# A change to a kernel

A Trainium2 kernel in raw Bass. Each change is traced through the code before it is run; then its result is given, and at the end why.

## The inputs

From the reference program:

~~~python
D_MODEL = 1024
BATCH = 1
SEQ = 256
DEPTH = 2
ATTN_HEAD_DIM = 64
ATTN_HEADS = D_MODEL // 256
ATTN_V_DIM = 2 * ATTN_HEAD_DIM
ATTN_QK_WIDTH = ATTN_HEADS * 2 * ATTN_HEAD_DIM
ATTN_V_WIDTH = ATTN_HEADS * ATTN_V_DIM
Q_BLOCK = 128
ROPE_THETA = 10000.0
SSM_GROUP_CH = 16
SSM_GROUPS = D_MODEL // 32
SSM_WIDTH = SSM_GROUPS * SSM_GROUP_CH
SSM_STATE = 64
SSM_DT_MIN = 1e-3
SSM_DT_MAX = 1e-1
N_BRANCHES = 2
OFF_K = ATTN_QK_WIDTH
OFF_V = OFF_K + ATTN_QK_WIDTH
OFF_U = OFF_V + ATTN_V_WIDTH
OFF_G = OFF_U + SSM_WIDTH
IN_WIDTH = OFF_G + N_BRANCHES * D_MODEL
D_FF = 256 * ((8 * D_MODEL // 3 + 255) // 256)
N_EXPERTS = 8
TOP_K = 2
MOE_BLOCK = 256
RMS_EPS = 1e-6
kernel_name = "hybrid_diffattn_s5_moe_encoder"
_drawn_inputs = setup_inputs
def setup_inputs(seed: int = 0) -> dict:
    key = jax.random.key(seed)
    ks = iter(jax.random.split(key, 40))
    f32 = jnp.float32
    n_dense = (DEPTH + 1) // 2
    n_moe = DEPTH // 2
    def nrm(shape, scale):
        return jax.random.normal(next(ks), shape, f32) * scale
    def gain(shape):
        return 1.0 + nrm(shape, 0.02)
    ssm_p = (DEPTH, 2, SSM_GROUPS, SSM_STATE)
    n_idx = jnp.arange(SSM_STATE, dtype=f32)
    return {
        "x": nrm((BATCH, SEQ, D_MODEL), 1.0),
        "norm_mix": gain((DEPTH, D_MODEL)),
        "w_in": nrm((DEPTH, D_MODEL, IN_WIDTH), D_MODEL ** -0.5),
        "attn_lambda": nrm((DEPTH, 4, ATTN_HEAD_DIM), 0.1),
        "attn_subln": gain((DEPTH, ATTN_V_DIM)),
        "ssm_lam_re": -0.5 + nrm(ssm_p, 0.01),
        "ssm_lam_im": math.pi * n_idx + nrm(ssm_p, 0.01),
        "ssm_log_dt": jax.random.uniform(next(ks), (DEPTH, 2, SSM_GROUPS), f32,
                                         math.log(SSM_DT_MIN), math.log(SSM_DT_MAX)),
        "ssm_b_re": nrm((DEPTH, 2, SSM_GROUPS, SSM_STATE, SSM_GROUP_CH), (2 * SSM_GROUP_CH) ** -0.5),
        "ssm_b_im": nrm((DEPTH, 2, SSM_GROUPS, SSM_STATE, SSM_GROUP_CH), (2 * SSM_GROUP_CH) ** -0.5),
        "ssm_c_re": nrm((DEPTH, 2, SSM_GROUPS, SSM_GROUP_CH, SSM_STATE), (2 * SSM_STATE) ** -0.5),
        "ssm_c_im": nrm((DEPTH, 2, SSM_GROUPS, SSM_GROUP_CH, SSM_STATE), (2 * SSM_STATE) ** -0.5),
        "ssm_d": nrm((DEPTH, SSM_WIDTH), 1.0),
        "w_glu": nrm((DEPTH, SSM_WIDTH, SSM_WIDTH), SSM_WIDTH ** -0.5),
        "w_branch": nrm((DEPTH, N_BRANCHES, ATTN_V_WIDTH, D_MODEL), ATTN_V_WIDTH ** -0.5),
        "w_out": nrm((DEPTH, D_MODEL, D_MODEL), D_MODEL ** -0.5),
        "norm_ffn": gain((DEPTH, D_MODEL)),
        "ffn_w1": nrm((n_dense, D_MODEL, D_FF), D_MODEL ** -0.5),
        "ffn_w3": nrm((n_dense, D_MODEL, D_FF), D_MODEL ** -0.5),
        "ffn_w2": nrm((n_dense, D_FF, D_MODEL), D_FF ** -0.5),
        "moe_router": nrm((n_moe, D_MODEL, N_EXPERTS), D_MODEL ** -0.5),
        "moe_w1": nrm((n_moe, N_EXPERTS, D_MODEL, D_FF), D_MODEL ** -0.5),
        "moe_w3": nrm((n_moe, N_EXPERTS, D_MODEL, D_FF), D_MODEL ** -0.5),
        "moe_w2": nrm((n_moe, N_EXPERTS, D_FF, D_MODEL), D_FF ** -0.5),
        "norm_final": gain((D_MODEL,)),
    }
def setup_inputs(seed=0):
    import zlib
    import numpy as np
    out = dict(_drawn_inputs(seed))
    spreads = {}
    factors = {}
    for name, (base, spread) in spreads.items():
        noise = np.random.default_rng([zlib.crc32(name.encode()), seed]).standard_normal(out[name].shape)
        drawn = base * np.exp(spread * noise) if base else spread * noise
        out[name] = __import__('jax').numpy.asarray(drawn.astype(out[name].dtype))
    for name, factor in factors.items():
        out[name] = (out[name] * factor).astype(out[name].dtype)
    return out
~~~

## The kernel

This version passes the check below. Parts that the changes do not touch are left out, as marked.

~~~python
import math
import concourse.bass as bass
from concourse import mybir
from contextlib import ExitStack
P = 128
SEQ, D = 256, 1024
TH = SEQ // P
KD = D // P
HEADS, HD = 4, 64
WA = HEADS * 2 * HD
NGATE = 2
IN_WIDTH = 4 * WA + NGATE * D
D_FF = 2816
NE = 8
MAXB = NE + 3
PAIRS, GC, NS = 16, 16, 64
EPS = 1e-6
TW = 2048
RAWS, SPLITS = 11, 3
FC = 256
NCH = D_FF // FC
MIX_TILES, FFN_TILES = 25, 3 * NCH
T_FFN0 = MIX_TILES
T_MIX1 = T_FFN0 + FFN_TILES
T_MOE = T_MIX1 + MIX_TILES
T_MIX = (0, T_MIX1)
# ... lines 27 to 38 stand in the diff
        names += [(l, "x", g) for g in range(4)] + [(l, "ct", g) for g in range(4)]
        names += [(l, "u", g) for g in range(2)] + [(l, "q", t) for t in range(2)] + [(l, "k", t) for t in range(2)]
        names += [(l, "b", g) for g in range(8)] + [(l, "cb", 0)]
# ... lines 42 to 49 left out
    return {name: n for n, name in enumerate(names)}
TURN = mixer_turns()
AT_ORDER = {name: n for n, name in enumerate(
# ... lines 53 to 60 stand in the diff
    def step(self, ins):
        ins.then_inc(self.sem, 1)
        self.n += 1
        self.eng.wait_ge(self.sem, self.n if self.turn is None else self.turn * self.per + self.n)
    def loop(self, turn, per):
        self.turn, self.per, self.start = turn, per, self.n
    def end(self, trips=None):
        assert self.n - self.start == self.per, (self.n - self.start, self.per)
        self.turn = None
        if trips is not None:
            self.n = self.start + trips * self.per
def build(nc, x, norm_mix, w_in, attn_lambda, attn_subln, ssm_lam_re, ssm_lam_im, ssm_log_dt, ssm_b_re, ssm_b_im,
          ssm_c_re, ssm_c_im, ssm_d, w_glu, w_branch, w_out, norm_ffn, ffn_w1, ffn_w3, ffn_w2, moe_router,
          moe_w1, moe_w3, moe_w2, norm_final, consts, out):
    f32, f32r, i32, u32 = mybir.dt.float32, mybir.dt.float32r, mybir.dt.int32, mybir.dt.uint32
    ACT, ALU, AX = mybir.ActivationFunctionType, mybir.AluOpType, mybir.AxisListType
    MUL, ADD, SUB = ALU.mult, ALU.add, ALU.subtract
    ctx = ExitStack()
    with ctx:
        def sb(name, shape, dt=f32):
            return ctx.enter_context(nc.sbuf_tensor(name, shape, dt))
        def sem(name):
            return ctx.enter_context(nc.semaphore(name))
        raw = sb("raw", [P, RAWS, TW])
        hi = sb("hi", [P, SPLITS, TW], f32r)
        lo = sb("lo", [P, SPLITS, TW], f32r)
        at_hi = sb("at_hi", [P, KD, SEQ], f32r)
        at_lo = sb("at_lo", [P, KD, SEQ], f32r)
        ht_hi = sb("ht_hi", [P, 2, SEQ], f32r)
        ht_lo = sb("ht_lo", [P, 2, SEQ], f32r)
        xres = sb("xres", [P, TH, D])
        gates = sb("gates", [P, TH, NGATE, D])
        qk = sb("qk", [P, 2, TH, WA])
        vreg = sb("vreg", [P, TH, WA])
        ureg = sb("ureg", [P, TH, WA])
        areg = sb("areg", [P, TH, WA])
        cst = sb("cst", [P, C_END])
# ... lines 98 to 104 stand in the diff
        gflat = gates[:, :, :, :].rearrange("p t g d -> p (t g d)")
        ssm = raw[:, 3:RAWS, :].rearrange("p s w -> p (s w)")
        def area(start, size):
            return ssm[:, start:start + size]
        bbt = area(0, 4096).rearrange("p (d r b c) -> p d r b c", d=2, r=2, b=8)
        cblk = area(4096, 4096).rearrange("p (k r d q g h) -> p k r d q g h", k=2, r=2, d=2, q=PAIRS, g=2)
# ... lines 111 to 129 left out
        banks = [ctx.enter_context(nc.psum_tensor(f"bank{i}", [P, 512], f32)) for i in range(8)]
        PJ, PY, PV, TR = banks[0:2], banks[2:4], banks[4:6], banks[6:8]
        raw_full = [sem(f"raw_full{i}") for i in range(RAWS)]
        hi_ready, lo_ready, tile_used = sem("hi_ready"), sem("lo_ready"), sem("tile_used")
# ... lines 134 to 151 left out
        zs_ready, zs_used, states_ready, y_done = sem("zs_ready"), sem("zs_used"), sem("states_ready"), sem("y_done")
        max_ready, exp_ready, w_ready, wt_tr, wt_ready = sem("max_ready"), sem("exp_ready"), sem("w_ready"), sem("wt_tr"), sem("wt_ready")
        o_ready, avar_ready, aroot_ready, a_ready = sem("o_ready"), sem("avar_ready"), sem("aroot_ready"), sem("a_ready")
        s_ready, tg_ready, s2_ready, gate_ready, m_ready, x_added = (sem("s_ready"), sem("tg_ready"), sem("s2_ready"),
                                                                     sem("gate_ready"), sem("m_ready"), sem("x_added"))
        qk_t_ready, u_ready, lam_ready, lam_exp = sem("qk_t_ready"), sem("u_ready"), sem("lam_ready"), sem("lam_exp")
        h_full, g_ready, h_done, ht_tr, ht_hi_ready, ht_lo_ready = (sem("h_full"), sem("g_ready"), sem("h_done"), sem("ht_tr"),
                                                                    sem("ht_hi_ready"), sem("ht_lo_ready"))
        ffn_done = sem("ffn_done")
        sel_ready, pos_full, routed, final_ready, stored = (sem("sel_ready"), sem("pos_full"), sem("routed"),
# ... lines 162 to 167 stand in the diff
        def raw_slot(t):
            return t % 3
# ... lines 170 to 176 stand in the diff
            first = min(i for i in range(FFN_TILES) if moe_slot(i) == s)
            return turn * (32 * FFN_TILES // RAWS) + 32 * (base + (j - first) // RAWS + 1)
        SS, VAR, RT, RI, MX, NB, RS, RR, C1 = 0, 2, 4, 6, 8, 10, 12, 14, 16
# ... lines 180 to 195 left out
        u_flat = ureg[:, :, :].rearrange("p t c -> p (t c)")
# ... lines 197 to 201 left out
        v_flat = vreg[:, :, :].rearrange("p t c -> p (t c)")
# ... lines 203 to 215 left out
        def wait_turn(eng, name):
            eng.wait_ge(tr_full, TURN[name] + 1)
            return TR[TURN[name] % 2]
        def use(l, i):
            return PJ_PER_LAYER * l + i
        def pj_read(l, i):
# ... lines 222 to 228 stand in the diff
        r_best = piece(336, 16).rearrange("p (t e) -> p t e", t=2)
        r_index = piece(352, 16).rearrange("p (t e) -> p t e", t=2).bitcast(u32)
        r_indexf = piece(368, 4).rearrange("p (t e) -> p t e", t=2)
        r_diff, r_exp, r_g = piece(372, 2), piece(374, 2), piece(376, 2)
        r_hot = piece(384, 32).rearrange("p (i t e) -> p i t e", i=2, t=2)
        sel = piece(416, 16).rearrange("p (t e) -> p t e", t=2)
# ... lines 235 to 248 stand in the diff
            sp.dma_start(xres[:, :, :], x[0, :, :].rearrange("(p t) d -> p t d", t=TH)).then_inc(loads, 16)
            sp.dma_start(cst[:, :], consts).then_inc(loads, 16)
            def load(slot, parts):
                for dst, src in parts:
                    sp.dma_start(dst, src).then_inc(raw_full[slot], 16)
            def split_k(slot, w, k0, c0, n):
                kk = TW // n
                dst = raw[:, slot, :].rearrange("p (k c) -> p k c", c=n)
                src = w[k0 * P:(k0 + kk) * P, c0:c0 + n].rearrange("(k p) c -> p k c", p=P)
                return [(dst[:, h * kk // 2:(h + 1) * kk // 2, :], src[:, h * kk // 2:(h + 1) * kk // 2, :]) for h in range(2)]
            def ffn_parts(slot, kind, c, w1, w3, w2):
                if kind == "c":
                    return split_k(slot, w2, c * FC // P, 0, D)
                k0 = 0 if kind == "a" else KD // 2
                dst = raw[:, slot, :].rearrange("p (k w c) -> p k w c", w=2, c=FC)
                return [(dst[:, :, i, :],
                         w[k0 * P:(k0 + 4) * P, c * FC:(c + 1) * FC].rearrange("(k p) c -> p k c", p=P))
                        for i, w in enumerate((w1, w3))]
            def static_tile(t, parts):
                slot = raw_slot(t)
# ... lines 269 to 274 stand in the diff
                    for kh in range(2):
# ... lines 276 to 281 stand in the diff
                for n in range(2):
# ... lines 283 to 288 stand in the diff
                static_tile(T_FFN0 + i, lambda s: ffn_parts(s, kind, 0, f1, f3, f2))
            with sp.Fori(0, NCH - 1) as c:
                for i, (kind, ahead) in enumerate((("a", 1), ("b", 1), ("c", 0))):
                    slot = raw_slot(T_FFN0 + 2 + i)
                    sp.wait_ge(lo_ready, 3 * c + (T_FFN0 + 2 + i - 2))
                    if kind == "c":
                        dst = raw[:, slot, :].rearrange("p (f c) -> p f c", c=D)
                        for f in range(2):
                            sp.dma_start(dst[:, f, :], f2[bass.ds(c * FC + f * P, P), :]).then_inc(raw_full[slot], 16)
                    else:
                        k0 = 0 if kind == "a" else 4
                        dst = raw[:, slot, :].rearrange("p (k w c) -> p k w c", w=2, c=FC)
                        for j, w in enumerate((f1, f3)):
                            src = w[k0 * P:(k0 + 4) * P, bass.ds(c * FC + FC, FC)].rearrange("(k p) c -> p k c", p=P)
# ... lines 303 to 322 stand in the diff
        @block.tensor
        def _(pe):
            def mm(o, a, b, start, stop):
                return pe.matmul(o, a, b, start=start, stop=stop)
            def three(o, a_hi, a_lo, b_hi, b_lo, start, stop):
                mm(o, a_hi, b_hi, start, False)
                mm(o, a_hi, b_lo, False, False)
                return mm(o, a_lo, b_hi, False, stop)
# ... lines 331 to 335 left out
            def transposes(name, sources):
                bank = open_turn(name)
                for i, src in enumerate(sources):
                    rows = src.shape[0]
                    last = pe.transpose(bank[:, i * rows:(i + 1) * rows], src, ident[0:rows, 0:rows])
                last.then_inc(tr_full, 1)
            def proj(t, l, i, k0, first, last):
                pe.wait_ge(lo_ready, t + 1)
                s = t % SPLITS
                for th in range(TH):
                    if first and i == PJ_PER_LAYER - 1:
                        pe.wait_ge(x_added, 8 * l + th + 1)
# ... lines 348 to 557 left out
            mm(bank[:, 16:24], ones, sel[:, 0, :], True, False)
            mm(bank[:, 16:24], ones, sel[:, 1, :], False, True).then_inc(tr_full, 1)
            def gather():
                for k in range(KD):
                    for th in range(TH):
# ... lines 563 to 622 stand in the diff
            def split(t, full_sem, full, src, slot, after=True):
                act.wait_ge(full_sem, full)
# ... lines 625 to 630 stand in the diff
            def at_part(l, kind, g, k0, kn, c0, scale=1.0):
                bank = wait_turn(act, (l, kind, g))
                act.activation(at_hi[:, k0:k0 + kn, c0:c0 + P], bank[:, 0:kn * P].rearrange("p (k c) -> p k c", k=kn),
                               ACT.Copy, scale=scale).then_inc(at_hi_ready, 1)
# ... lines 635 to 642 left out
            def evac(name, dst, bank_cols=512):
                bank = wait_turn(act, name)
                act.activation(dst, bank[:, 0:bank_cols], ACT.Copy).then_inc(tr_free[TURN[name] % 2], 1)
            def from_pj(l, i, tile, dst, func, scale=1.0, view=None, sig=None):
                for th in range(TH):
                    if th == 0:
                        act.wait_ge(pj0_full, use(l, i) + 1)
                    else:
                        act.wait_ge(tile_used, tile + 1)
                    src = PJ[th][:, :] if view is None else view(PJ[th][:, :])
                    act.activation(dst(th), src, func, scale=scale).then_inc(pj_free[th], 1)
            def probs_of(l, j):
                act.wait_ge(max_ready, 8 * l + j + 1)
                for c in range(2):
                    m = act.activation(probs[:, c, :], TR[TURN[(l, f"sc{c}", j)] % 2][:, 0:SEQ], ACT.Exp, bias=col(NB + c),
                                       scale=HD ** -0.5, accum_out=col(RS + c))
# ... lines 659 to 687 left out
            def mixer(l):
# ... lines 689 to 738 left out
                act.wait_ge(y_done, PAIRS * (l + 1))
                for th in range(TH):
                    act.activation(s_act[:, th, :], PY[th][:, :], ACT.Gelu).then_inc(s_ready, 1)
# ... lines 742 to 746 left out
                act.wait_ge(tile_used, t + 19)
                for th in range(TH):
                    at_part(l, "s2", th, 4, 4, th * P, scale=0.5)
                split_static(t + 21)
                split_static(t + 22)
                act.wait_ge(tile_used, t + 21)
                for g in range(4):
# ... lines 754 to 762 stand in the diff
                    at_part(l, "h", g, 4 * (g % 2), 4, (g // 2) * P)
                load_gain(norm_mix[1, :] if l == 0 else norm_final)
            def evac_heads(l, kind, th, dst):
                bank = wait_turn(act, (l, kind, th))
                act.activation(dst[:, :, th * P:(th + 1) * P], bank[:, :].rearrange("p (h s) -> p h s", h=HEADS),
                               ACT.Copy).then_inc(tr_free[TURN[(l, kind, th)] % 2], 1)
# ... lines 769 to 786 left out
            act.activation(row(R_sh), row(R_red), ACT.Sin, scale=0.5).then_inc(act_par, 1)
            mixer(0)
            def silu2(full0, used1):
                for th in range(TH):
                    act.wait_ge(h_full if th == 0 else tile_used, full0 if th == 0 else used1)
                    act.activation(v_flat[:, th * FC:(th + 1) * FC], PJ[th][:, 0:FC], ACT.Silu).then_inc(g_ready, 1)
            def hidden_hi(n, cols):
                act.wait_ge(ht_tr, n)
                act.activation(ht_hi[:, :, 0:cols], TR[0][:, 0:2 * cols].rearrange("p (f s) -> p f s", f=2),
                               ACT.Copy).then_inc(ht_hi_ready, 1)
# ... lines 797 to 814 left out
            act.wait_ge(x_added, 8)
# ... lines 816 to 819 left out
            act.activation(r_exp, r_diff, ACT.Exp).then_inc(gate_exp, 1)
            def gathered(n):
                act.wait_ge(xe_full, n)
# ... lines 823 to 856 stand in the diff
            own = Order(dve, dve_own)
            tt, ts, stt = dve.tensor_tensor, dve.tensor_scalar, dve.scalar_tensor_tensor
# ... lines 859 to 864 stand in the diff
                bank = TR[TURN[(l, kind, g)] % 2]
                dve.wait_ge(at_hi_ready, at_count(l, kind, g))
                src = bank[:, 0:kn * P].rearrange("p (k c) -> p k c", k=kn)
                dst, first = at_lo[:, k0:k0 + kn, c0:c0 + P], at_hi[:, k0:k0 + kn, c0:c0 + P].bitcast(f32)
                if scale is None:
                    tt(dst, src, first, SUB).then_inc(at_lo_ready, 1)
                else:
                    stt(dst, src, scale, first, MUL, SUB).then_inc(at_lo_ready, 1)
            def norm(stage, done):
                dve.wait_ge(sq_ready, stage + 1)
                ts(col(VAR, 2), col(SS, 2), 1.0 / D, EPS, MUL, ADD).then_inc(var_ready, 1)
# ... lines 876 to 878 left out
                for th in range(TH):
                    stt(xn[:, th, :], xres[:, th, :], col(RI + th), gain, MUL, MUL).then_inc(done, 1)
            def rotary(l, i, tile, dst):
                cos_t, sin_t = (cst[:, c:c + 128].rearrange("p (t c) -> p t c", t=2) for c in (C_COS, C_SIN))
                for th in range(TH):
                    if th == 0:
                        dve.wait_ge(pj0_full, use(l, i) + 1)
                    else:
                        dve.wait_ge(tile_used, tile + 1)
# ... lines 888 to 949 left out
            def mixer(l):
# ... lines 951 to 978 left out
                ts(col(AV, 8), col(AS, 8), 1.0 / P, EPS, MUL, ADD).then_inc(avar_ready, 1)
# ... lines 980 to 995 left out
                for th in range(TH):
                    dve.wait_ge(pj_free[th], pj_read(l, 10))
                    stt(s_gated[:, th, :], s_gated[:, th, :], 1.0, s_act[:, th, :], ADD, MUL).then_inc(s2_ready, 1)
# ... lines 999 to 1003 left out
                gated(l, 12, t + 20, 1, 1)
                for g in range(4):
                    at_part(l, "m", g, 4 * (g % 2), 4, (g // 2) * P, scale=0.5)
# ... lines 1007 to 1015 stand in the diff
                    at_part(l, "h", g, 4 * (g % 2), 4, (g // 2) * P)
            TWO_PI_A = 6.28125
            TWO_PI_B = round((2 * math.pi - TWO_PI_A) * 2 ** 20) / 2 ** 20
# ... lines 1019 to 1036 left out
            dve.tensor_reduce(col(LSUM, 4), lamp, AX.X, ADD).then_inc(lam_ready, 1)
# ... lines 1038 to 1075 left out
            def hidden_lo(n, cols):
                dve.wait_ge(ht_hi_ready, n)
                tt(ht_lo[:, :, 0:cols], TR[0][:, 0:2 * cols].rearrange("p (f s) -> p f s", f=2),
                   ht_hi[:, :, 0:cols].bitcast(f32), SUB).then_inc(ht_lo_ready, 1)
# ... lines 1080 to 1110 left out
            tt(r_diff, r_best[:, :, 1], r_best[:, :, 0], SUB).then_inc(sel_early, 1)
# ... lines 1112 to 1125 left out
            own.step(tt(cols[:, 1, :, 0:NE], r_hot[:, 0, :, :], r_hot[:, 1, :, :], ADD))
            bank = wait_turn(dve, "pos")
            pos = bank[:, 0:16].rearrange("p (t e) -> p t e", t=2)
            own.step(stt(r_pos, pos, 1.0, sel, ADD, MUL))
            own.step(ts(cols[:, 0, :, 0:NE], r_pos, -1.0, None, ADD))
# ... lines 1131 to 1142 stand in the diff
                own.step(ts(cols[:, 0, :, NE + k], cols[:, 0, :, NE + k], -1000.0, None, ADD))
# ... lines 1144 to 1156 stand in the diff
                for g in range(2):
                    m = tt(at_lo[:, 4 * g:4 * g + 4, 0:P], banks[4 + g][:, :].rearrange("p (k c) -> p k c", k=4),
# ... lines 1159 to 1201 stand in the diff
            dve.reciprocal(col(RI, 2), col(RT, 2)).then_inc(inv_ready, 1)
            dve.wait_ge(inv_ready, 1)
            dve.wait_ge(gain_in, 80)
            for th in range(TH):
                stt(xn[:, th, :], xres[:, th, :], col(RI + th), gain, MUL, MUL).then_inc(final_ready, 1)
        @block.gpsimd
        def _(pool):
# ... lines 1209 to 1298 left out
            def turn_forward(l, q):
# ... lines 1300 to 1307 left out
                for r, op in enumerate((SUB, ADD)):
                    for d in range(2):
                        dst = xs[:, r, 0, 1:P + 1] if d == 0 else xs[:, r, 1, P - 1::-1]
# ... lines 1311 to 1348 left out
    half = HD // 2
# ... lines 1350 to 1370 left out
~~~

## The check

Each version is built for the chip and then run in the instruction-level simulator with its race detector on. The run must end, and the outputs must be finite and agree with the reference within bounds. A version can fail by a data race, a semaphore race, a deadlock, NaN or inf, wrong values, a read of memory that it has not written, or a refusal by the build. The simulator fills memory that was never written with NaN and refuses most reads of bytes that still belong to an earlier tile.

## Change 1, to the kernel above

~~~diff
--- before.py
+++ after.py
@@ -27,12 +27,6 @@
 C_ID, C_TRI, C_ONE, C_IOTA, C_MASK, C_PAT, C_COS, C_SIN = 0, 128, 256, 384, 512, 640, 672, 800
 C_END = 928
 W_IN_ORDER = [3, 0, 1, 2, 4, 5, 6, 7]
-def ffn_order():
-    order = [("a", 0), ("b", 0)]
-    for c in range(NCH - 1):
-        order += [("a", c + 1), ("b", c + 1), ("c", c)]
-    return order + [("c", NCH - 1)]
-FFN_ORDER = ffn_order()
 def mixer_turns():
     names = ["par"]
     for l in range(2):
@@ -53,8 +47,8 @@
     [("x", g) for g in range(4)] + [("a", t) for t in range(2)] + [("s", t) for t in range(2)]
     + [("s2", t) for t in range(2)] + [("m", g) for g in range(4)] + [("h", g) for g in range(4)])}
 AT_PER_LAYER = len(AT_ORDER)
+AHEAD = 8
 PJ_PER_LAYER = 15
-LOOKAHEAD = 2
 class Order:
     def __init__(self, eng, sem):
         self.eng, self.sem, self.n, self.turn, self.per = eng, sem, 0, None, 0
@@ -98,7 +92,7 @@
         par = sb("par", [P, 7, 64])
         subln = sb("subln", [P, 2, P])
         small = sb("small", [P, 96])
-        table = sb("table", [P, 4], i32)
+        table = sb("table", [P, 5], i32)
         ident = cst[:, C_ID:C_ID + P]
         xn = qk[:, :, :, :].rearrange("p a t c -> p (a t c)").rearrange("p (t d) -> p t d", t=TH)
         gain = areg[:, :, :].rearrange("p t c -> p (t c)")
@@ -162,6 +156,7 @@
                                                             sem("final_ready"), sem("stored"))
         gate_exp, router_in, place_ready, pg_full, gt_ready = (sem("gate_exp"), sem("router_in"), sem("place_ready"),
                                                                sem("pg_full"), sem("gt_ready"))
+        ye_hi_ready = sem("ye_hi_ready")
         xe_full, xe_hi_ready, xe_lo_ready, ye_ready, comb_full = (sem("xe_full"), sem("xe_hi_ready"), sem("xe_lo_ready"),
                                                                   sem("ye_ready"), sem("comb_full"))
         out_ready = sem("out_ready")
@@ -170,7 +165,13 @@
         def raw_uses(slot, before):
             return sum(1 for t in range(before) if raw_slot(t) == slot)
         def moe_slot(j):
-            return (j + 3) % RAWS
+            return (list(range(3, RAWS)) + [raw_slot(T_MOE - 3 + i) for i in range(3)])[j % RAWS]
+        def moe_tile(j):
+            if j < 2:
+                return "ab"[j], 0, 0
+            c, i = (j - 2) // 3, (j - 2) % 3
+            g = c if i == 2 else c + 1
+            return "abc"[i], g % NCH, g // NCH
         def moe_full_value(j, turn):
             s = moe_slot(j)
             base = raw_uses(s, T_MOE) if s < 3 else 0
@@ -222,7 +223,6 @@
             return (PJ_PER_LAYER - 2) * l + i + 1
         def piece(start, size):
             return gflat[:, start:start + size]
-        place_gates = piece(0, SEQ)
         cols = piece(256, 48).rearrange("p (a t e) -> p a t e", a=2, t=2)
         column = small[:, 72:76].rearrange("p (a t) -> p a t", a=2)
         r_logit = piece(320, 16).rearrange("p (t e) -> p t e", t=2)
@@ -235,14 +235,17 @@
         r_pos = piece(432, 16).rearrange("p (t e) -> p t e", t=2)
         r_over, r_rank, r_one = piece(448, 8), piece(456, 8), piece(464, 8)
         r_tmp = piece(472, 16).rearrange("p (t e) -> p t e", t=2)
-        r_tab = piece(488, 4)
+        r_tab = piece(488, 5)
         router = piece(512, 64).rearrange("p (k e) -> p k e", k=KD)
         place = vreg[:, 1, 0:256].rearrange("p (t s) -> p t s", t=2)
-        gated_places = vreg[:, 1, 256:512].rearrange("p (t s) -> p t s", t=2)
         dskip = small[:, 76:92].rearrange("p (l b) -> p l b", l=2)
         zero_mark = small[:, 92:93]
         dve_rows, sel_early, inv_ready = sem("dve_rows"), sem("sel_early"), sem("inv_ready")
         BC_LOADS = 16 * 8
+        place_gate = small[:, 93:94]
+        comb_banks = (TR[0], TR[1], PV[0], PV[1])
+        def h_bank(c):
+            return TR[1] if c % NCH == NCH - 1 else PJ[c % NCH % 2]
         block = ctx.enter_context(nc.Block())
         @block.sync
         def _(sp):
@@ -269,6 +272,11 @@
                 if t >= 3:
                     sp.wait_ge(lo_ready, t - 2)
                 load(slot, parts(slot))
+            def expert_tile(j, here, after):
+                kind, c, which = moe_tile(j)
+                m1, m3, m2 = [m[0, bass.ds(after if which else here, 1), :, :].rearrange("e a b -> (e a) b")
+                              for m in (moe_w1, moe_w3, moe_w2)]
+                load(moe_slot(j), ffn_parts(moe_slot(j), kind, c, m1, m3, m2))
             def mixer(l):
                 t = T_MIX[l]
                 for n in W_IN_ORDER:
@@ -276,6 +284,8 @@
                         static_tile(t, lambda s: split_k(s, w_in[l, :, :], 4 * kh, 512 * n, 512))
                         t += 1
                 for b, n in ((0, 0), (0, 1), (None, 0), (1, 0), (1, 1)):
+                    if l == 1 and (b, n) == (1, 1):
+                        sp.wait_ge(y_done, 2 * PAIRS)
                     w = w_glu[l, :, :] if b is None else w_branch[l, b, :, :]
                     static_tile(t, lambda s: split_k(s, w, 0, 512 * n, 512))
                     t += 1
@@ -283,6 +293,9 @@
                     for kh in range(2):
                         static_tile(t, lambda s: split_k(s, w_out[l, :, :], 4 * kh, 512 * n, 512))
                         t += 1
+                        if l == 1:
+                            for j in (4 * n + 2 * kh, 4 * n + 2 * kh + 1):
+                                expert_tile(j, 0, 0)
             mixer(0)
             f1, f3, f2 = ffn_w1[0, :, :], ffn_w3[0, :, :], ffn_w2[0, :, :]
             for i, kind in enumerate("ab"):
@@ -303,20 +316,28 @@
                             sp.dma_start(dst[:, :, j, :], src).then_inc(raw_full[slot], 16)
             static_tile(T_MIX1 - 1, lambda s: ffn_parts(s, "c", NCH - 1, f1, f3, f2))
             mixer(1)
-            def expert(e, turn):
-                m1, m3, m2 = [m[0, bass.ds(e, 1), :, :].rearrange("e a b -> (e a) b") for m in (moe_w1, moe_w3, moe_w2)]
-                for j, (kind, c) in enumerate(FFN_ORDER):
-                    sp.wait_ge(lo_ready, turn * FFN_TILES + (T_MOE + j - RAWS + 2))
-                    load(moe_slot(j), ffn_parts(moe_slot(j), kind, c, m1, m3, m2))
-            sp.wait_ge(y_done, 2 * PAIRS)
-            with sp.Fori(0, NE) as e:
-                expert(e, e)
+            def expert(turn, here, after):
+                for j in range(AHEAD, FFN_TILES + AHEAD):
+                    kind, c, which = moe_tile(j)
+                    if after is None:
+                        if which:
+                            continue
+                        j = min(j, FFN_TILES - 1)
+                    sp.wait_ge(lo_ready, turn * FFN_TILES + (T_MOE + j - RAWS + 1))
+                    if after is None and j == FFN_TILES - 1:
+                        m2 = moe_w2[0, bass.ds(here, 1), :, :].rearrange("e a b -> (e a) b")
+                        load(moe_slot(j), split_k(moe_slot(j), m2, (NCH - 1) * FC // P, 0, D))
+                    else:
+                        expert_tile(j, here, after)
+            with sp.Fori(0, NE - 1) as e:
+                expert(e, e, e + 1)
             sp.wait_ge(routed, 1)
-            nb = sp.value_load(table[0:1, 0:1], min_val=NE, max_val=MAXB)
-            with sp.If(nb > NE):
-                with sp.Fori(NE, nb) as b:
-                    e = sp.value_load(table[0:1, bass.ds(b - (NE - 1), 1)], min_val=0, max_val=NE - 1)
-                    expert(e, b)
+            last = sp.value_load(table[0:1, 0:1], min_val=NE - 1, max_val=MAXB - 1)
+            def expert_of(b):
+                return sp.value_load(table[0:1, bass.ds(b - (NE - 2), 1)], min_val=0, max_val=NE - 1)
+            with sp.Fori(NE - 1, last) as b:
+                expert(b, expert_of(b), expert_of(b + 1))
+            expert(last, expert_of(last), None)
             sp.wait_ge(final_ready, 2)
             sp.dma_start(out[0, :, :].rearrange("(p t) d -> p t d", t=TH), xn).then_inc(stored, 16)
             sp.wait_ge(stored, 16)
@@ -563,60 +584,78 @@
                         m = mm(banks[4 + k // 4][:, (k % 4) * P:(k % 4 + 1) * P], xn[:, th, k * P:(k + 1) * P],
                                place[:, th, :], th == 0, th == 1)
                 m.then_inc(xe_full, 1)
-            def tile_at(turn, j):
-                return turn * FFN_TILES + (T_MOE + j)
+            def up(b, c, half):
+                j = 3 * c - 1 + half if c > 0 else half
+                s = (T_MOE + j) % SPLITS
+                pe.wait_ge(lo_ready, b * FFN_TILES + (T_MOE + j + 1))
+                if half == 0 and c == NCH - 1:
+                    pe.wait_ge(gt_ready, b + 1)
+                if half == 0 and c == NCH:
+                    pe.wait_ge(xe_lo_ready, b + 2)
+                for k in range(4):
+                    m = three(h_bank(c)[:, :], at_hi[:, 4 * half + k, 0:P], at_lo[:, 4 * half + k, 0:P],
+                              hi[:, s, k * 512:(k + 1) * 512], lo[:, s, k * 512:(k + 1) * 512],
+                              half == 0 and k == 0, half == 1 and k == 3)
+                m.then_inc(tile_used, 1)
+            def hidden_t(b, c):
+                pe.wait_ge(h_done, b * NCH + (2 * NCH + c + 1))
+                if c == 1:
+                    pe.wait_ge(x_added, b * 4 + 12)
+                for f in range(2):
+                    m = pe.transpose(TR[0][:, f * P:(f + 1) * P], v_flat[:, FC + f * P:FC + (f + 1) * P], ident)
+                m.then_inc(ht_tr, 1)
+            def down(b, c, j):
+                s = (T_MOE + j) % SPLITS
+                pe.wait_ge(lo_ready, b * FFN_TILES + (T_MOE + j + 1))
+                pe.wait_ge(ht_lo_ready, b * NCH + (NCH + c + 1))
+                if c == NCH:
+                    pe.wait_ge(ye_ready, b + 1)
+                for f in range(2):
+                    for n in range(2):
+                        m = three(banks[2 + n][:, :], ht_hi[:, f, 0:P], ht_lo[:, f, 0:P],
+                                  hi[:, s, f * D + n * 512:f * D + (n + 1) * 512],
+                                  lo[:, s, f * D + n * 512:f * D + (n + 1) * 512],
+                                  c % NCH == 0 and f == 0, c == NCH - 1 and f == 1)
+                m.then_inc(tile_used, 1)
+            def combine(b):
+                pe.wait_ge(gt_ready, b + 1)
+                pe.wait_ge(ye_ready, b + 1)
+                for i, bank in enumerate(comb_banks):
+                    th, n = i // 2, i % 2
+                    mm(bank[:, :], ht_hi[:, th, P:2 * P], at_hi[:, 4 * n:4 * n + 4, P:2 * P], True, False)
+                    mm(bank[:, :], ht_hi[:, th, P:2 * P], at_lo[:, 4 * n:4 * n + 4, P:2 * P], False, True).then_inc(comb_full, 1)
+            def expert_step(b, c, final=False):
+                ahead = not (final and c == NCH - 1)
+                if ahead:
+                    up(b, c + 1, 0)
+                hidden_t(b, c)
+                if ahead:
+                    up(b, c + 1, 1)
+                down(b, c, FFN_TILES - 1 if final and c == NCH - 1 else 3 * c + 4)
+                if c == 3:
+                    for th in range(TH):
+                        pe.transpose(TR[1][:, th * P:(th + 1) * P], place[:, th, :], ident)
+                    for th in range(TH):
+                        m = mm(TR[1][:, TH * P:TH * P + 1], place[:, th, :], column[:, 1, th:th + 1], th == 0, th == 1)
+                    m.then_inc(pg_full, 1)
+                if c == 8 and not final:
+                    pe.wait_ge(place_ready, b + 2)
+                    gather()
+                if c == NCH:
+                    combine(b)
             pe.wait_ge(place_ready, 1)
             gather()
-            nb = pe.value_load(table[0:1, 0:1], min_val=NE, max_val=MAXB)
-            with pe.Fori(0, nb) as b:
-                def up(c, ja, jb):
-                    for half, j in enumerate((ja, jb)):
-                        s = (T_MOE + j) % 3
-                        pe.wait_ge(lo_ready, tile_at(b, j) + 1)
-                        if half == 0 and c >= 2:
-                            pe.wait_ge(h_done, b * NCH + (2 * NCH + c - 1))
-                        for k in range(4):
-                            m = three(banks[c % 2][:, :], at_hi[:, 4 * half + k, 0:P], at_lo[:, 4 * half + k, 0:P],
-                                      hi[:, s, k * 512:(k + 1) * 512], lo[:, s, k * 512:(k + 1) * 512],
-                                      half == 0 and k == 0, half == 1 and k == 3)
-                        m.then_inc(tile_used, 1)
-                def hidden_t(c):
-                    pe.wait_ge(h_done, b * NCH + (2 * NCH + c + 1))
-                    for f in range(2):
-                        m = pe.transpose(TR[0][:, f * P:(f + 1) * P], v_flat[:, FC + f * P:FC + (f + 1) * P], ident)
-                    m.then_inc(ht_tr, 1)
-                def down(c, j):
-                    s = (T_MOE + j) % 3
-                    pe.wait_ge(lo_ready, tile_at(b, j) + 1)
-                    pe.wait_ge(ht_lo_ready, b * NCH + (NCH + c + 1))
-                    for f in range(2):
-                        for n in range(2):
-                            m = three(banks[2 + n][:, :], ht_hi[:, f, 0:P], ht_lo[:, f, 0:P],
-                                      hi[:, s, f * D + n * 512:f * D + (n + 1) * 512],
-                                      lo[:, s, f * D + n * 512:f * D + (n + 1) * 512], c == 0 and f == 0, c == NCH - 1 and f == 1)
-                    m.then_inc(tile_used, 1)
-                pe.wait_ge(xe_lo_ready, b + 1)
-                up(0, 0, 1)
-                for c in range(NCH - 1):
-                    up(c + 1, 3 * c + 2, 3 * c + 3)
-                    if c == 0:
-                        pe.wait_ge(x_added, b * 4 + 12)
-                    hidden_t(c)
-                    down(c, 3 * c + 4)
-                    if c == 6:
-                        pe.wait_ge(place_ready, b + 2)
-                        for th in range(TH):
-                            m = pe.transpose(TR[1][:, th * P:(th + 1) * P], gated_places[:, th, :], ident)
-                        m.then_inc(pg_full, 1)
-                gather()
-                hidden_t(NCH - 1)
-                down(NCH - 1, FFN_TILES - 1)
-                pe.wait_ge(gt_ready, b + 1)
-                pe.wait_ge(ye_ready, b * 2 + 2)
-                for i in range(4):
-                    th, n = i // 2, i % 2
-                    mm((TR[1], banks[2], banks[3], TR[0])[i][:, :], place_gates[:, th * P:(th + 1) * P],
-                       u_flat[:, n * 512:(n + 1) * 512], True, True).then_inc(comb_full, 1)
+            pe.wait_ge(xe_lo_ready, 1)
+            for half in range(2):
+                up(0, 0, half)
+            expert_step(0, 0)
+            last = pe.value_load(table[0:1, 0:1], min_val=NE - 1, max_val=MAXB - 1)
+            with pe.Fori(0, last) as b:
+                for c in range(1, NCH + 1):
+                    expert_step(b, c)
+            for c in range(1, NCH):
+                expert_step(last, c, True)
+            combine(last)
         @block.scalar
         def _(act):
             own = Order(act, act_own)
@@ -625,6 +664,9 @@
                 if after:
                     act.wait_ge(tile_used, t - (SPLITS - 1))
                 act.activation(hi[:, slot, :], src, ACT.Copy).then_inc(hi_ready, 1)
+            def split_moe(b, j):
+                slot = moe_slot(j)
+                split(b * FFN_TILES + (T_MOE + j), raw_full[slot], moe_full_value(j, b), raw[:, slot, :], (T_MOE + j) % SPLITS)
             def split_static(t):
                 s = raw_slot(t)
                 split(t, raw_full[s], 32 * (raw_uses(s, t) + 1), raw[:, s, :], t % SPLITS, t >= SPLITS)
@@ -754,9 +796,11 @@
                     at_part(l, "m", g, 4 * (g % 2), 4, (g // 2) * P, scale=0.5)
                 split_static(t + 23)
                 split_static(t + 24)
-                if l == 0:
-                    split_static(t + 25)
-                    split_static(t + 26)
+                for i in range(2):
+                    if l == 0:
+                        split_static(t + 25 + i)
+                    else:
+                        split_moe(0, i)
                 act.wait_ge(x_added, 8 * l + 4)
                 squares(2 * l + 1)
                 for g in range(4):
@@ -823,34 +867,45 @@
                 for g in range(2):
                     m = act.activation(at_hi[:, 4 * g:4 * g + 4, 0:P], banks[4 + g][:, :].rearrange("p (k c) -> p k c", k=4), ACT.Copy)
                 m.then_inc(xe_hi_ready, 1)
+            def silu(b, c):
+                act.wait_ge(tile_used, b * FFN_TILES + (T_MOE + (3 * c if c > 0 else 1) + 1))
+                act.activation(v_flat[:, 0:FC], h_bank(c)[:, 0:FC], ACT.Silu).then_inc(g_ready, 1)
+            def result_hi(b, used):
+                act.wait_ge(tile_used, used)
+                for n in range(2):
+                    m = act.activation(at_hi[:, 4 * n:4 * n + 4, P:2 * P], PY[n][:, :].rearrange("p (k c) -> p k c", k=4),
+                                       ACT.Copy, scale=place_gate)
+                m.then_inc(ye_hi_ready, 1)
+            def expert_step(b, c, final=False):
+                if c == NCH:
+                    result_hi(b, b * FFN_TILES + (T_MOE + FFN_TILES + 2))
+                if c >= 0:
+                    split_moe(b, FFN_TILES - 1 if final and c == NCH - 1 else 3 * c + 4)
+                    hidden_hi(b * NCH + (NCH + c + 1), P)
+                if c == 3:
+                    act.wait_ge(pg_full, b + 1)
+                    act.activation(ht_hi[:, :, P:2 * P], TR[1][:, 0:SEQ].rearrange("p (t c) -> p t c", t=TH), ACT.Copy)
+                    act.activation(place_gate, TR[1][:, SEQ:SEQ + 1], ACT.Copy).then_inc(gt_ready, 1)
+                if not (final and c + 2 >= NCH):
+                    split_moe(b, 3 * c + 5)
+                if not (final and c + 1 >= NCH):
+                    silu(b, c + 1)
+                if c == NCH - 2 and not final:
+                    gathered(b + 2)
+                if not (final and c + 2 >= NCH):
+                    split_moe(b, 3 * c + 6)
             gathered(1)
+            expert_step(0, -1)
+            expert_step(0, 0)
             act.wait_ge(routed, 1)
-            nb = act.value_load(table[0:1, 0:1], min_val=NE, max_val=MAXB)
-            with act.Fori(0, nb) as b:
-                def split_moe(j):
-                    slot = moe_slot(j)
-                    split(b * FFN_TILES + (T_MOE + j), raw_full[slot], moe_full_value(j, b), raw[:, slot, :], (T_MOE + j) % 3)
-                def silu(c, j):
-                    act.wait_ge(tile_used, b * FFN_TILES + (T_MOE + j + 1))
-                    act.activation(v_flat[:, 0:FC], banks[c % 2][:, 0:FC], ACT.Silu).then_inc(g_ready, 1)
-                split_moe(0)
-                split_moe(1)
-                for c in range(NCH - 1):
-                    split_moe(3 * c + 2)
-                    silu(c, 1 if c == 0 else 3 * c)
-                    split_moe(3 * c + 3)
-                    split_moe(3 * c + 4)
-                    hidden_hi(b * NCH + (NCH + c + 1), P)
-                    if c == 6:
-                        act.wait_ge(pg_full, b + 1)
-                        act.activation(place_gates, TR[1][:, 0:SEQ], ACT.Copy).then_inc(gt_ready, 1)
-                silu(NCH - 1, 3 * (NCH - 1))
-                split_moe(FFN_TILES - 1)
-                gathered(b + 2)
-                hidden_hi(b * NCH + 2 * NCH, P)
-                act.wait_ge(tile_used, b * FFN_TILES + (T_MOE + FFN_TILES))
-                act.activation(u_flat[:, 0:512], banks[2][:, :], ACT.Copy).then_inc(ye_ready, 1)
-            act.wait_ge(x_added, nb * 4 + 12)
+            last = act.value_load(table[0:1, 0:1], min_val=NE - 1, max_val=MAXB - 1)
+            with act.Fori(0, last) as b:
+                for c in range(1, NCH + 1):
+                    expert_step(b, c)
+            for c in range(1, NCH):
+                expert_step(last, c, True)
+            result_hi(last, last * FFN_TILES + (T_MOE + FFN_TILES))
+            act.wait_ge(x_added, last * 4 + 16)
             squares(4)
         @block.vector
         def _(dve):
@@ -859,6 +914,8 @@
             def split(t, slot, src):
                 dve.wait_ge(hi_ready, t + 1)
                 tt(lo[:, slot, :], src, hi[:, slot, :].bitcast(f32), SUB).then_inc(lo_ready, 1)
+            def split_moe(b, j):
+                split(b * FFN_TILES + (T_MOE + j), (T_MOE + j) % SPLITS, raw[:, moe_slot(j), :])
             def split_static(t):
                 split(t, t % SPLITS, raw[:, raw_slot(t), :])
             def at_part(l, kind, g, k0, kn, c0, scale=None):
@@ -1007,9 +1064,11 @@
                 split_static(t + 23)
                 split_static(t + 24)
                 add_out(l, 13, t + 22, 0)
-                if l == 0:
-                    split_static(t + 25)
-                    split_static(t + 26)
+                for i in range(2):
+                    if l == 0:
+                        split_static(t + 25 + i)
+                    else:
+                        split_moe(0, i)
                 add_out(l, 14, t + 24, 1)
                 norm(2 * l + 1, xn_ready)
                 for g in range(4):
@@ -1131,12 +1190,13 @@
             ts(r_over, bank[:, 16:24], float(P), None, ALU.is_gt).then_inc(tr_free[TURN["pos"] % 2], 1)
             wait_read(dve, "pos")
             own.step(dve.tensor_tensor_scan(r_rank, cst[:, C_ONE:C_ONE + NE], r_over, 0.0, MUL, ADD))
-            own.step(ts(r_tab[:, 0:1], r_rank[:, NE - 1:NE], float(NE), None, ADD))
+            own.step(ts(r_tab[:, 0:1], r_rank[:, NE - 1:NE], float(NE - 1), None, ADD))
+            own.step(dve.memset(r_tab[:, 1:2], float(NE - 1)))
             own.step(ts(r_pos, cols[:, 0, :, 0:NE], 1000.0 - P, None, ADD))
             for k in range(MAXB - NE):
                 own.step(stt(r_one, r_rank, float(k + 1), r_over, ALU.is_equal, MUL))
                 own.step(tt(r_tmp[:, 0, :], r_one, experts_row, MUL))
-                own.step(dve.tensor_reduce(r_tab[:, k + 1:k + 2], r_tmp[:, 0, :], AX.X, ADD))
+                own.step(dve.tensor_reduce(r_tab[:, k + 2:k + 3], r_tmp[:, 0, :], AX.X, ADD))
                 one = r_one.unsqueeze(1).broadcast_to([P, 2, NE])
                 own.step(tt(r_tmp, r_pos, one, MUL))
                 own.step(dve.tensor_reduce(cols[:, 0, :, NE + k], r_tmp, AX.X, ADD))
@@ -1144,13 +1204,9 @@
                 own.step(tt(r_tmp, cols[:, 1, :, 0:NE], one, MUL))
                 own.step(dve.tensor_reduce(cols[:, 1, :, NE + k], r_tmp, AX.X, ADD))
             dve.tensor_copy(table[:, :], r_tab).then_inc(routed, 1)
-            def places(dst, scaled):
-                for th in range(TH):
-                    if scaled:
-                        m = ts(dst[:, th, :], cst[:, C_IOTA:C_IOTA + P], column[:, 0, th:th + 1], column[:, 1, th:th + 1],
-                               ALU.is_equal, MUL)
-                    else:
-                        m = ts(dst[:, th, :], cst[:, C_IOTA:C_IOTA + P], column[:, 0, th:th + 1], None, ALU.is_equal)
+            def places():
+                for th in range(TH):
+                    m = ts(place[:, th, :], cst[:, C_IOTA:C_IOTA + P], column[:, 0, th:th + 1], None, ALU.is_equal)
                 return m
             def gathered(n):
                 dve.wait_ge(xe_hi_ready, n)
@@ -1159,43 +1215,56 @@
                            at_hi[:, 4 * g:4 * g + 4, 0:P].bitcast(f32), SUB)
                 m.then_inc(xe_lo_ready, 1)
             own.step(dve.tensor_copy(column, cols[:, :, :, 0]))
-            places(place, False).then_inc(place_ready, 1)
+            places().then_inc(place_ready, 1)
             gathered(1)
-            dve.wait_ge(routed, 1)
-            nb = dve.value_load(table[0:1, 0:1], min_val=NE, max_val=MAXB)
-            with dve.Fori(0, nb) as b:
-                own.loop(b, 3)
-                def split_moe(j):
-                    split(b * FFN_TILES + (T_MOE + j), (T_MOE + j) % 3, raw[:, moe_slot(j), :])
-                def hidden(c):
-                    dve.wait_ge(g_ready, b * NCH + (2 * NCH + c + 1))
-                    dve.wait_ge(ht_tr, b * NCH + (NCH + c))
-                    tt(v_flat[:, FC:2 * FC], v_flat[:, 0:FC], banks[c % 2][:, FC:2 * FC], MUL).then_inc(h_done, 1)
-                split_moe(0)
-                split_moe(1)
-                for c in range(NCH - 1):
-                    split_moe(3 * c + 2)
-                    hidden(c)
-                    split_moe(3 * c + 3)
-                    split_moe(3 * c + 4)
-                    hidden_lo(b * NCH + (NCH + c + 1), P)
-                    if c == 4:
-                        dve.wait_ge(place_ready, b + 1)
-                        own.step(dve.tensor_copy(column, cols[:, :, :, bass.ds(b, 1)].rearrange("p a t o -> p a (t o)")))
-                        own.step(places(gated_places, True))
-                        own.step(dve.tensor_copy(column, cols[:, :, :, bass.ds(b + 1, 1)].rearrange("p a t o -> p a (t o)")))
-                        places(place, False).then_inc(place_ready, 1)
-                hidden(NCH - 1)
-                split_moe(FFN_TILES - 1)
-                gathered(b + 2)
-                hidden_lo(b * NCH + 2 * NCH, P)
-                dve.wait_ge(tile_used, b * FFN_TILES + (T_MOE + FFN_TILES))
-                dve.tensor_copy(u_flat[:, 512:1024], banks[3][:, :]).then_inc(ye_ready, 1)
-                for i in range(4):
+            def hidden(b, c):
+                dve.wait_ge(g_ready, b * NCH + (2 * NCH + c + 1))
+                dve.wait_ge(ht_tr, b * NCH + (NCH + c))
+                tt(v_flat[:, FC:2 * FC], v_flat[:, 0:FC], h_bank(c)[:, FC:2 * FC], MUL).then_inc(h_done, 1)
+            def result_lo(b):
+                dve.wait_ge(ye_hi_ready, b + 1)
+                for n in range(2):
+                    m = stt(at_lo[:, 4 * n:4 * n + 4, P:2 * P], PY[n][:, :].rearrange("p (k c) -> p k c", k=4), place_gate,
+                            at_hi[:, 4 * n:4 * n + 4, P:2 * P].bitcast(f32), MUL, SUB)
+                m.then_inc(ye_ready, 1)
+            def add_block(b):
+                for i, bank in enumerate(comb_banks):
                     z = xres[:, i // 2, (i % 2) * 512:(i % 2 + 1) * 512]
                     dve.wait_ge(comb_full, b * 4 + (i + 1))
-                    tt(z, z, (TR[1], banks[2], banks[3], TR[0])[i][:, :], ADD).then_inc(x_added, 1)
+                    tt(z, z, bank[:, :], ADD).then_inc(x_added, 1)
+            def expert_step(b, c, final=False):
+                if c == NCH:
+                    result_lo(b)
+                if c >= 0:
+                    split_moe(b, FFN_TILES - 1 if final and c == NCH - 1 else 3 * c + 4)
+                    hidden_lo(b * NCH + (NCH + c + 1), P)
+                if not (final and c + 2 >= NCH):
+                    split_moe(b, 3 * c + 5)
+                if not (final and c + 1 >= NCH):
+                    hidden(b, c + 1)
+                if c == 5 and not final:
+                    dve.wait_ge(gt_ready, b + 1)
+                    own.step(dve.tensor_copy(column, cols[:, :, :, bass.ds(b + 1, 1)].rearrange("p a t o -> p a (t o)")))
+                    places().then_inc(place_ready, 1)
+                if c == NCH - 2 and not final:
+                    gathered(b + 2)
+                if not (final and c + 2 >= NCH):
+                    split_moe(b, 3 * c + 6)
+                if c == NCH:
+                    add_block(b)
+            expert_step(0, -1)
+            expert_step(0, 0)
+            dve.wait_ge(routed, 1)
+            last = dve.value_load(table[0:1, 0:1], min_val=NE - 1, max_val=MAXB - 1)
+            with dve.Fori(0, last) as b:
+                own.loop(b, 1)
+                for c in range(1, NCH + 1):
+                    expert_step(b, c)
                 own.end()
+            for c in range(1, NCH):
+                expert_step(last, c, True)
+            result_lo(last)
+            add_block(last)
             dve.wait_ge(sq_ready, 5)
             ts(col(VAR, 2), col(SS, 2), 1.0 / D, EPS, MUL, ADD).then_inc(var_ready, 1)
             dve.wait_ge(root_ready, 5)
~~~

### Trace

1. Hunks in order.
- `ffn_order` and `LOOKAHEAD` go; `AHEAD = 8` is added; `table` grows from 4 to 5 int32.
- `ye_hi_ready` is new. `moe_slot` is remapped and `moe_tile` is new.
- `place_gates` and `gated_places` go. `r_tab` gets 5 columns. `place_gate = small[:, 93:94]`, `comb_banks` and `h_bank` are new.
- SP: the `y_done` wait moves before tile (1,1). Eight expert tiles load during w_out. `expert` is rotated, and the `If` around the second `Fori` goes.
- PE: `up`, `hidden_t`, `down`, `combine` and `expert_step` form a rotated pipeline.
- ACT and DVE: matching steps, with two MoE splits inside `mixer(1)`. The table constants shift by one.

2. Slots. T_MIX1 = 58 and T_MOE = 83. Tiles 80, 81, 82 sit in raw slots 2, 0, 1, so `moe_slot` gives 3..10, 2, 0, 1. SP waits `T_MOE + j - RAWS + 1`: j=8 needs lo_ready 81 (tile 80 split), j=9 needs 82, j=19 needs 92 (tile j=8 split). Each wait names exactly the slot's previous tenant. 33 tiles is three rounds of 11, so `moe_full_value` adds 96 per turn. Slot 1 at j=32 has first=10, the third use. The values agree.

3. Tile order. `moe_tile`: 0=a0, 1=b0, 2=a1, 3=b1, 4=c0, 31=c9, 32=a0 next, 33=b0 next, 34=c10, 37=c0 next, 40=c1 next. A turn loads j=8..40. The final turn skips `which` tiles and maps 34 to 32, with rows from block 20 of w2. PE takes 3c+2, 3c+3, 3c+4, and 32 for the last down. ACT and DVE split 3c+4, 3c+5, 3c+6. Final c=8 splits 28, 29, 30; c=9 splits 31; c=10 splits 32. All four engines agree.

4. Early expert loads. Could slots 3..10 still hold SSM data? `sp.wait_ge(y_done, 2 * PAIRS)` precedes tile 78. Tile 79 then waits lo_ready 77, and expert tiles 0 and 1 follow. Formerly they followed tile 82's wait of 80. If anything read after y_done, such as `s_act`, lies in `area`, this is weaker. Its definition is left out; the printed `bbt` and `cblk` are SSM operands. No printed line shows a fault.
Can SP waiting for y_done before tile 78 block y? Y feeds Gelu, and then tile 76 for the GLU. The printed PE and ACT lines do not make y depend on tile 78.

5. Start. ACT splits 83 and 84 need tile_used 81 and 82. DVE splits them after `add_out(l, 13...)`, which tile 81 needs through x_added, so PE advances. `gathered(1)` follows. Step -1: split 2 needs tile_used 83, `silu` needs 85, split 3 needs 84. PE `up(0,0,*)` supplies 85. Step 0: split 4 needs 85; PE runs tile 2, `hidden_t(0)` on h_done 23, tile 3, then tile 4 on ht_lo_ready 12. Split 5 needs 86, `silu(1)` 87, split 6 87. No cycle.

6. Middle trip, c=3 to c=5. PE writes TR[1] with two transposes and column 256, then pg_full. TR[1]'s previous readers are `add_block`, covered by `hidden_t` at c=1 waiting `b * 4 + 12`. The start=True matmul clears bits, not the transposed data (the Trainium skill, PSUM page). ACT copies to `ht_hi[:, :, P:2 * P]` and `place_gate`, then gt_ready. DVE at c=5 waits gt_ready b+1 before changing `column` and `place`; PE read both before pg_full. `own.loop(b, 1)` has one step per trip.
`up(b,10,0)` overwrites TR[1] after gt_ready b+1.

7. Is `place_gate`, a scalar operand written and read by ACT itself, ordered? The VectorE page of the Trainium skill warns that a ScalarE result used as the next `scale` can be stale. Here `result_hi` waits tile_used of b*33+118, which PE reaches only after `up(b,10,0)` waited for gt_ready. That closes the read after write through PE. DVE's read follows ye_hi_ready. The next write follows PE's pg_full, after ye_ready.

8. End of a trip. c=8: PE waits place_ready b+2 and gathers into banks 4 and 5; their add_block reads closed at c=1. c=9: ACT `silu(10)` waits for tile 30, the last up of this block, and only then does `gathered` overwrite `at_hi[..., 0:P]`. `up(b,11,0)` waits xe_lo_ready b+2. c=11: `result_hi` waits for count T_MOE+35, tile 34 included. `down(b,11)` restarts PY after ye_ready b+1. TR[0] was read before ht_lo_ready. `combine` then writes TR[0], TR[1], PV[0], PV[1]; h_bank(10) was read before h_done of c=11. No bank is shared at one time.

9. H banks and buffers. `up(b,c+1,0)` lost its h_done wait. Bank c+1 was last c-1, and `hidden_t(b,c-1)` already waited for that h_done. 11 takes PJ0 (last 8) and 12 takes PJ1 (last 9). `silu(c+1)` rewrites v_flat after `hidden_hi(c)` saw ht_tr, which follows h_done. Closed.

10. Values. Column 256 gives, per slot, the sum over tokens of place times gate. `combine` multiplies 0/1 places by gated hi and lo parts, so one pass each suffices. Padded slots get gate 0. x_added after the last block is 12+4(last+1), matching `last * 4 + 16`. The f32r operands pair with f32r. The moving operand is [P,4,128] against a [P,512] output: 512 elements fit one bank; whether the builder insists on equal rank is not shown.

11. Table. Index 0 = overflow+7, 1 = 7, 2..4 = overflow experts. `b - (NE - 2)` gives 1 for b=7 and 4 for 10, inside 5 columns. `cols` at b+1 is at most 10 of 12. r_tab 488..492 stays below 512. PE's unguarded load follows place_ready 1, issued after the table write.

12. `with sp.Fori(NE - 1, last)` has zero trips when no expert exceeds 128 tokens, likely with a mean of 64. The old `If(nb > NE)` excluded that case. Should `Fori` test at its bottom, SP would reload expert 7's tiles over live slots. The printed lines do not say where it tests, so this stays the main open risk, with step 4's aliases second.

13. Weighing: tile counts, slots, banks and the transitive orders all close. The riskiest new access is `place_gate` as ACT's scale, closed by `pe.wait_ge(gt_ready, b + 1)` ahead of `up(b,10,0)`. No certain fault follows from the printed code, so the forecast is a pass, with the unguarded zero-trip loop as the reserve.

Verdict before the run: it passes the check (chance of passing: 69 in 100).

### Result

The version failed with a data race.

~~~text
RaceCondition: Single-core race (core 0)
WRITE(raw) without proper synchronization with prior op READ(raw) which is DVE instruction #1164, but this WRITE is only synchronized with DVE instructions through #1162. The current op is SDMA packets on HWDGE queue of SP (qSPDynamicHW) engines 0,1,2,3,4,5,6,7,8,9,10,11,12,13,14,15 (#712 on engine 0).
Prior Instruction I-8403 : DVE TensorTensor wait:S[hi_ready]>=R[DVE_tmp_8400] out=[dt.float32r@lo_set+4096:[[6144, 128], [1, 2048]]] in=[dt.float32@raw_set+4096:[[22528, 128], [1, 2048]], dt.float32@hi_set+4096:[[6144, 128], [1, 2048]]] op=AluOpType.subtract  update:S[lo_ready]++1
Current Instruction I-1035 :  SP DMACopy out=[dt.float32@raw_set+4096:[[22528, 128], [512, 4], [1, 256]], R64[SP_bcreg0_lo:SP_bcreg0_hi]] in=[dt.float32@in_moe_w1_dram_set:R[SP_tmp_1033][[2816, 128], [360448, 4], [1, 256]], R64[SP_bcreg0_lo:SP_bcreg0_hi]] queue=qSPDynamicHW mode=Copy oob_is_err=True cce_op=AluOpType.bypass single_packet=False ant_dge_precooked=True  update:S[raw_full2]+=16
~~~

## Trying a fix

Step 12. With `last` 7, a bottom-tested `sp.Fori` runs once: j=40 waits 7*33+113 (tile 29, likely #1162). `expert(last, ...)` then restarts at j=8, whose count 7*33+81 has passed; I-1035 overwrites slot 2 under tile 30's read, #1164. The dropped `sp.If` must return.

~~~diff
--- before.py
+++ after.py
@@ -336,6 +336,7 @@
             def expert_of(b):
                 return sp.value_load(table[0:1, bass.ds(b - (NE - 2), 1)], min_val=0, max_val=NE - 1)
-            with sp.Fori(NE - 1, last) as b:
-                expert(b, expert_of(b), expert_of(b + 1))
+            with sp.If(last > NE - 1):
+                with sp.Fori(NE - 1, last) as b:
+                    expert(b, expert_of(b), expert_of(b + 1))
             expert(last, expert_of(last), None)
             sp.wait_ge(final_ready, 2)
~~~

With `last` 7 the guard skips the extra turn, so j=8 of `expert(last, ...)` waits for exactly tile 30 of turn 6, and the loads match the other engines' counts again. Their loops start at 0 and need no guard. The final turn's end and the closing norm have not been proved by the run, and `last` is used again after the `If`. The final tiles and counts close on paper, so a pass is likely. Chance of passing: 84 in 100.

The patched version passed the check.

The run confirms that the guard closes the race and that the rest passes, the final turn included; the patched version was not run on a chip. The patch cures the fault: the stray turn of loads is gone, and with overflow blocks the loop runs as before. It gives up one simplification of the change, the `Fori` without an `If`. The other loops with the bound `last` start at 0 and need no guard.

## Why change 1 failed

The deciding rule comes from message and repair: `sp.Fori(NE - 1, last)` runs its body once even when `last` equals its start. Before the change, `with sp.If(nb > NE):` kept the loop from being entered with nothing to do.

If a chip's loop runs the same way, it is harmed. Besides the overwrite, the stray trip puts the next `a` tile (j=32) in slot 1, where the final turn expects w2's last block, and its `raw_full` increments satisfy ACT's wait. Those wrong values were not run.

The trace in hindsight. Step 12 found the spot, then left it as a reserve: "The printed lines do not say where it tests". Step 13 ranked it below a pass. The removed `with sp.If(nb > NE):` around a loop that would otherwise have had nothing to do was the printed evidence that a zero-trip `Fori` needs a guard. Step 12 itself judged zero overflow likely, yet never replayed the waits for two calls of turn 7.

Step 2's "Each wait names exactly the slot's previous tenant" holds only if each turn runs once. The same limit applies to step 3's "All four engines agree": with `last` equal to 7, SP loads turn 7 twice while the other engines consume it once. Step 13's "tile counts, slots, banks and the transitive orders all close" therefore fails on SP's side. Naming `place_gate` the riskiest access was also wrong. Step 4's alias doubt is no reported fault, and those lines are unchanged in the patched version.

To carry over. When a change removes an `If` around a runtime-bounded `Fori`, or adds such a loop without one, take the case where start equals end, assume one body trip unless the code shows otherwise, and replay the semaphore waits of whatever follows with the same turn number.
